# A change to a kernel

A Trainium2 kernel in raw Bass. Each change is traced through the code before it is run; then its result is given, and at the end why.

## The inputs

From the reference program:

~~~python
D_MODEL = 1024
BATCH = 1
SEQ = 1024
DEPTH = 2
N_HEADS = D_MODEL // 128
QK_NOPE_DIM = 64
QK_ROPE_DIM = 32
QK_HEAD_DIM = QK_NOPE_DIM + QK_ROPE_DIM
V_HEAD_DIM = 64
ATTN_WIDTH = N_HEADS * V_HEAD_DIM
Q_LORA_RANK = D_MODEL // 4
KV_LORA_RANK = D_MODEL // 4
ROPE_THETA = 10000.0
Q_BLOCK = 128
FOURIER_WIDTH = D_MODEL // 2
FOURIER_GROUP_DIM = 128
N_FOURIER_GROUPS = FOURIER_WIDTH // FOURIER_GROUP_DIM
N_BRANCHES = 2
NORM_EPS = 1e-6
IN_WIDTH = (Q_LORA_RANK + KV_LORA_RANK + QK_ROPE_DIM + ATTN_WIDTH
            + 2 * FOURIER_WIDTH + N_BRANCHES * D_MODEL)
DEPTH_2 = 1
D_MIX = D_MODEL
ATT_HEADS = 8
ATT_HEAD_DIM = 64
ATT_WIDTH = ATT_HEADS * ATT_HEAD_DIM
KV_LATENT = 128
IDX_HEADS = 8
IDX_DIM = 32
TOPK_MAX = 256
SSM_WIDTH = D_MIX - ATT_WIDTH
GROUP_CH = 16
N_GROUPS = SSM_WIDTH // GROUP_CH
STATE = 64
DT_MIN = 0.001
DT_MAX = 0.1
LN_EPS = 1e-5
RMS_EPS = 1e-6
DEEPNORM_ALPHA = (2 * DEPTH_2) ** 0.25
DEEPNORM_BETA = (8 * DEPTH_2) ** -0.25
def setup_inputs(seed=0):
    out = dict(first_inputs(seed))
    for name, value in second_inputs(seed + 1).items():
        if name != "x":
            out[name + "_2"] = value
    return out
def setup_inputs(seed=0):
    import zlib
    import numpy as np
    out = dict(_drawn_inputs(seed))
    spreads = {}
    factors = {'norm_g': 4.479,
     'q_latent_g': 8.0,
     'kv_latent_g': 8.0,
     'w_uq': 3.597,
     'w_ukv': 3.25,
     'q_head_g': 8.0,
     'k_head_g': 8.0,
     'w_attn_proj': 3.245,
     'b_merge': 8.0,
     'kv_norm_g_2': 8.0,
     'w_uk_2': 3.288,
     'w_uv_2': 2.678,
     'log_dt_2': 64.0,
     'a_re_2': 64.0,
     'a_im_2': 64.0,
     'b_re_2': 64.0,
     'b_im_2': 64.0,
     'c_re_2': 64.0,
     'c_im_2': 64.0,
     'b_glu_2': 64.0,
     'ln_b_2': 5.699}
    for name, (base, spread) in spreads.items():
        noise = np.random.default_rng([zlib.crc32(name.encode()), seed]).standard_normal(out[name].shape)
        drawn = base * np.exp(spread * noise) if base else spread * noise
        out[name] = __import__('jax').numpy.asarray(drawn.astype(out[name].dtype))
    for name, factor in factors.items():
        out[name] = (out[name] * factor).astype(out[name].dtype)
    return out
~~~

## The kernel

This version passes the check below. Parts that the changes do not touch are left out, as marked.

~~~python
from contextlib import ExitStack
import numpy as np
import concourse.bass as bass
from concourse import mybir
ALU = mybir.AluOpType
ACT = mybir.ActivationFunctionType
AX = mybir.AxisListType
F32 = mybir.dt.float32
F32R = mybir.dt.float32r
P = 128
S = 1024
D = 1024
NT = S // P
KD = D // P
L = 2
H = 8
QL = KVL = 256
NOPE, ROPE, VD = 64, 32, 64
QK = NOPE + ROPE
HR = ROPE // 2
AW = H * VD
FW = 512
FG = FW // P
QF = S // 4
# ... lines 25 to 29 left out
UNITS = H * NT
N_ROWS = KD + 4 + 2 * KD
ROUND = [1 + 2 * NT, 2 * NT, 8, NT, 4 * NT, NT + 1, 8, 0, 8, 8, 8 * KD, 2 * NT]
FIXED = [UNITS // 2, 0, UNITS // 2, 0, UNITS + 1, UNITS + 1, H + 1, 4 * H - 2]
CHUNKS = [(3, "c"), (1, "u"), (2, "up"), (1, "dft"), (1, "zf"), (1, "za")]
CHUNKS += [(4, f"gate{m}") for m in range(KD)] + [(1, "out0"), (1, "out1")]
W_SLOTS = 2
C_COLS = QL + KVL + ROPE
# ... lines 38 to 42 left out
CH, NG, NST = 16, 32, 64
SW = CH * NG
CL = 8
NC = S // CL
NPAIR = NG // 2
HP = NPAIR // 4
# ... lines 49 to 53 left out
NIDX = C2_GA - C2_C
# ... lines 55 to 62 left out
SEARCHED = (7, 6, 5)
SEARCH_STEPS = 32
START = [("x", 0)] + [s for t in range(NT - 1) for s in (("x", t + 1), ("c", t))] + [("c", NT - 1)]
X_FIRST = 2
C_PIECES = {(0, 0): 1, (0, 4): 2, (0, 7): 3, (1, 0): 4, (1, 4): 5}
# ... lines 68 to 80 stand in the diff
def y_parts(m):
    return [(0, 8)] if m < 3 else [(0, 2), (m, 8)] if m < 7 else [(7, 8)]
def y_back(m):
    return 2 * max(0, m - 2) + 2 * (m == 7)
class Banks:
    def __init__(self, full, free):
        self.full, self.free = full, free
        self.n = [1] * 8
    def count(self, b):
        return self.n[b]
    def take(self, b):
        self.n[b] += 1
        return self.n[b] - 1
    def skip(self, n):
        for i in range(n):
            self.n[i % 8] += 1
class Steps:
    def __init__(self, eng, sem):
        self.eng, self.sem, self.n = eng, sem, 0
# ... lines 100 to 107 left out
def build(nc, a, out):
    with ExitStack() as ctx:
        def sb(name, shape, dt=F32):
            return ctx.enter_context(nc.sbuf_tensor(name, shape, dt))
        def sb2(name, rounded, shape):
            with nc.sbuf_tensor(name, shape, F32) as plain:
                pass
            return plain, sb(rounded, shape, F32R)
        def sem(name):
            return ctx.enter_context(nc.semaphore(name))
        PS = ctx.enter_context(nc.psum_tensor("PS", [P, 8, 512], F32))
        hT, hHi = sb2("hT", "hHi", [P, KD, S])
        R0, uHi = sb2("R0", "uHi", [P, 8, 1024])
        R1, hLo = sb2("R1", "hLo", [P, 8, 1024])
        R2a, R2aR = sb2("R2a", "R2aR", [P, 4, 1024])
        R2b, R2bR = sb2("R2b", "R2bR", [P, 4, 1024])
        R3a, R3aR = sb2("R3a", "R3aR", [P, 4, 1024])
        R3b, R3bR = sb2("R3b", "R3bR", [P, 4, 1024])
        W, WR = sb2("W", "WR", [P, W_SLOTS, KD * C_COLS])
        identP, identR = sb2("ident", "identR", [P, P])
        ident = identR[:, :].bitcast(F32)
        dft_d = sb("dft_d", [P, 2 * P])
        u_mid = sb("u_mid", [P, FG, P])
        with nc.sbuf_tensor("signs", [P, S], mybir.dt.int8) as signs:
            pass
        rows_cos = sb("rows_cos", [P, 2 * P])
        rows = rows_cos[:, 0:P]
        cosT = rows_cos[:, P:2 * P].rearrange("p (t c) -> p t c", t=NT)
        sinT = sb("sinT", [P, NT, HR])
        eps = sb("eps", [P, 1])
        pT = sb("pT", [P, N_ROWS])
        gq = sb("gq", [P, QK])
        gk = sb("gk", [P, QK])
        ssx = sb("ssx", [P, NT])
        rsx = sb("rsx", [P, NT])
        ssc = sb("ssc", [P, 2 * NT])
        ssh = sb("ssh", [P, 2, NT, H])
        rsh = sb("rsh", [P, 2, NT, H])
        kpe = sb("kpe", [P, NT, ROPE])
        kro = sb("kro", [P, NT, ROPE])
        rt, rtR = sb2("rt", "rtR", [P, 4, NT, HR])
        rtp = sb("rtp", [P, 4, NT, HR])
# ... lines 150 to 155 stand in the diff
        xn = [R2a[:, t, :] if t < 4 else R2b[:, t - 4, :] for t in range(NT)]
        c_tok = R2a[:, :, :].rearrange("p a b -> p (a b)").rearrange("p (t c) -> p t c", t=NT)
        cT = R2b
        uT = R3a
        once = R3b
        cHi, cLo = R2aR, R2bR
        fold = R3a[:, :, :].rearrange("p g (e s) -> p g e s", e=4)
        V = R2a[:, :, :].rearrange("p a b -> p (a b)").rearrange("p (j c) -> p j c", j=NT)
        fT = R3b
        odd = R3a[:, 0:2, :].rearrange("p a b -> p (a b)").rearrange("p (g s) -> p g s", g=FG)
        v_mid = R3a[0:1, 2, 0:512]
        r0 = R0[:, :, :].rearrange("p a b -> p (a b)")
        r1 = R1[:, :, :].rearrange("p a b -> p (a b)")
        q_tok = r0[:, 0:NT * H * QK].rearrange("p (t c) -> p t c", t=NT)
        stage = r0[:, NT * H * QK:NT * H * QK + 2 * NT * P].rearrange("p (s t c) -> p s t c", s=2, t=NT)
        tmp = r0[:, NT * H * QK:NT * H * QK + 1024].rearrange("p (i c) -> p i c", i=2)
        k_tok = r1[:, 0:4096].rearrange("p (t h c) -> p t h c", t=NT, h=H)
        v_tok = r1[:, 4096:8192].rearrange("p (t h c) -> p t h c", t=NT, h=H)
        r2a = R2a[:, :, :].rearrange("p a b -> p (a b)")
        Pb = [R2b[:, 0, :], R2b[:, 1, :]]
        PT = [R2b[:, 2, :], R2b[:, 3, :]]
# ... lines 177 to 182 stand in the diff
        mT = R0
        yLo = [R2aR[:, k, :] for k in range(4)] + [R3bR[:, k, :] for k in range(4)]
        yHi = [R3aR[:, 2 + j, :] if j < 2 else uHi[:, j, :] for j in range(8)]
        hTmp = [uHi[:, k, :] for k in range(KD)]
# ... lines 187 to 191 left out
        cw_q7 = rtR[:, :, :, :].rearrange("p a b c -> p (a b c)")[:, 0:QL + ROPE].unsqueeze(1)
        cw_kv = cw[:, 4096 - KD * KVL:4096].rearrange("p (k c) -> p k c", k=KD)
        cwLo = WR[:, 0, :].rearrange("p (k c) -> p k c", k=KD)
        cwRaw = W[:, 0, :].rearrange("p (k c) -> p k c", k=KD)
        junk = rtp[:, :, :, :].rearrange("p a b c -> p (a b c)")
        wqHi = WR[:, 1, 0:2 * H * QK].rearrange("p (k c) -> p k c", k=2)
        wkvHi = WR[:, 1, 2304:4352].rearrange("p (k c) -> p k c", k=2)
# ... lines 199 to 208 left out
        sg = R3a[:, :, :].rearrange("p a b -> p (a b)").rearrange("p (i c) -> p i c", c=512)
        def flat(t):
            return t[:, :, :].rearrange("p a b -> p (a b)")
        r3a, r3b, r2b, hTf = flat(R3a), flat(R3b), flat(R2b), flat(hT)
# ... lines 213 to 241 left out
            return w[:, 1, 0:4096].rearrange("p (k c) -> p k c", k=4)[:, :, m * P:(m + 1) * P]
        prow = r3b[:, 3328:3712].rearrange("p (i c) -> p i c", i=3)
        lrow = r3b[0:NPAIR, 3712:3714]
        drow = r3b[0:NG, 3716:3716 + CH]
        craw = r3b[:, 0:1024].rearrange("p (i c) -> p i c", i=8)
        lam = r3b[:, 1024:1072].rearrange("p (i q) -> p i q", i=3)
        scr = r3b[:, 1088:1088 + 40 * NPAIR].rearrange("p (i q) -> p i q", i=40)
        CT = flat(u_mid).rearrange("p (i q c) -> p i q c", i=2, q=NPAIR)
        Bb = rt[:, :, :, :].rearrange("p a b c -> p (a b c)").rearrange("p (i q c) -> p i q c", i=2, q=NPAIR)
        Braw = r3b[:, 1728:2240].rearrange("p (i q c) -> p i q c", i=2, q=NPAIR)
        s5c = gk[:, 0:3 * NPAIR].rearrange("p (i q) -> p i q", i=3)
        apow = kpe[:, :, :].rearrange("p a b -> p (a b)").rearrange("p (i q j) -> p i q j", i=2, q=NPAIR)
        def part(t, lo, f, n=1024):
            return t[:, lo + n * (f % 2):lo + n * (f % 2) + n]
        G = [part(r3b, 0, f).rearrange("p (i q j c) -> p i q j c", i=2, q=HP, j=CL) for f in range(2)]
# ... lines 257 to 271 left out
        qT2 = R3a
        wuk = r2b[:, 3072:3584]
        wukT = CT.rearrange("p i q c -> p (i q c)").rearrange("p (m c) -> p m c", m=4)
# ... lines 275 to 283 left out
        ki4Hi = flat(R3bR)[:, 2304:2304 + KD * 4 * ID].rearrange("p (k c) -> p k c", k=KD)
# ... lines 285 to 287 left out
        r0R, r2aR, r2bR, r3aR, r3bR = flat(uHi), flat(R2aR), flat(R2bR), flat(R3aR), flat(R3bR)
# ... lines 289 to 291 left out
        stageT = r0R[:, NT * H * QK:NT * H * QK + 2 * NT * P].rearrange("p (s t c) -> p s t c", s=2, t=NT)
# ... lines 293 to 301 left out
        xres = nc.dram_tensor("xres", (S, D), F32, kind="Internal").ap()
        rsums = nc.dram_tensor("rsums", (H, S), F32, kind="Internal").ap()
        full = [sem(f"bank_full{b}") for b in range(8)]
        free = [sem(f"bank_free{b}") for b in range(8)]
# ... lines 306 to 328 left out
        s_odd = sem("odd_part_copied")
        s_sq = sem("head_squares_ready")
        s_ss = sem("head_sums_ready")
        s_ssall = sem("all_head_sums_ready")
        s_hstd = sem("head_std_ready")
# ... lines 334 to 339 stand in the diff
        s_rsw = sem("sums_written")
        s_bc = sem("sums_spread")
        s_ulo = sem("h_rest_ready_for_u")
        s_uwhi = sem("u_weights_rounded")
        s_uwlo = sem("u_weights_rest_ready")
# ... lines 345 to 414 left out
        def w_tile(eng, l, i, m):
            s = loaded(eng, l, i)
            return W[:, s, 0:4096].rearrange("p (k c) -> p k c", k=8)[:, :, m * P:(m + 1) * P]
# ... lines 418 to 420 left out
        def up_weights(slot):
            return [slot[:, 0:2 * H * QK]] + [slot[:, 2 * H * QK + k * 1024:2 * H * QK + (k + 1) * 1024] for k in range(2)]
        def w_row(eng, l, i, k):
            return W[:, loaded(eng, l, i), k * 512:(k + 1) * 512]
        def unit_weights(eng, l, c):
# ... lines 426 to 428 left out
            return W[:, s, (c % 2) * 1024:(c % 2 + 1) * 1024].rearrange("p (k c) -> p k c", k=8)
        def y_weights(w, l, m, lo, hi):
            return w[:, (6 + m) % W_SLOTS, 2048 + lo * P:2048 + hi * P]
        def y_weights_hi(l, m, lo, hi):
            return WR[:, (6 + m) % W_SLOTS, 3072 + lo * P:3072 + hi * P]
# ... lines 434 to 436 left out
        def key_weights(eng):
            eng.wait_ge(w_in_slot[0], 16 * (L * W_DMAS[0] + 3))
            w = W[:, 0, 0:KD * NIDX].rearrange("p (k c) -> p k c", k=KD)[:, :, NIDX - ID:NIDX]
# ... lines 440 to 443 left out
        def _(pe):
            bk = Banks(full, free)
            pe.wait_ge(s_ident, 17)
            pe.wait_ge(s_init, 3)
            def begin(b):
                pe.wait_ge(free[b], bk.take(b))
                return PS[:, b, :]
            def turn(o, x):
                return pe.transpose(o.bitcast(F32R), x, identR[:, :])
            def weights(l, i):
                s = i % W_SLOTS
                pe.wait_ge(w_in_slot[s], 16 * (l * W_DMAS[s] + sum(n for n, _ in CHUNKS[s:i + 1:W_SLOTS])))
                return W[:, s, :]
# ... lines 457 to 479 left out
            for l in range(L):
                if l == 0:
                    rows_turn(0)
                for i, (what, t) in enumerate(START):
# ... lines 484 to 489 left out
                    for j, (lo, hi) in enumerate(((0, QL + ROPE), (QL + ROPE, C_COLS))):
# ... lines 491 to 507 left out
                for m in range(4):
# ... lines 509 to 512 left out
                    for n in range(2):
                        b = 2 * m + n
                        o = begin(b)
                        ns = slice(n * 512, (n + 1) * 512)
                        for k in range(KD):
                            if m == n == 0:
                                pe.wait_ge(s_ulo, l * KD + k + 1)
                            mm = pe.matmul(o, uwHi[m % 2][:, k, :], uHi[:, k, ns], start=(k == 0), stop=False)
                            if m == n == k == 0:
                                mm.then_inc(w_used[0], 1)
                            mm = pe.matmul(o, uwHi[m % 2][:, k, :], hLo[:, k, ns], start=False, stop=False)
                            if n == k == 0 and m > 0:
                                mm.then_inc(s_uwdone, 1)
                            mm = pe.matmul(o, uwLo[m % 2][:, k, :], uHi[:, k, ns], start=False, stop=(k == 7))
                        mm.then_inc(full[b], 1)
                wqLo = WR[:, 0, 0:2 * H * QK].rearrange("p (k c) -> p k c", k=2)
                wkvLo = WR[:, 0, 2 * H * QK:2 * H * QK + 2048].rearrange("p (k c) -> p k c", k=2)
                for i in range(4 * NT):
                    kv, t, j = i // 16, i % 16 // 2, i % 2
                    w, whi, wlo = ((4 * QK, wqHi, wqLo), (512, wkvHi, wkvLo))[kv]
# ... lines 533 to 536 left out
                    for k in range(2):
                        ch, cl = cHi[:, 2 * kv + k, t * P:(t + 1) * P], cLo[:, 2 * kv + k, t * P:(t + 1) * P]
                        cols = slice(j * w, (j + 1) * w)
# ... lines 540 to 548 left out
                for j in range(NT):
                    o = begin(j % 8)
                    e, s0 = j // 4, (j % 2) * P
                    for g in range(FG):
# ... lines 553 to 559 left out
                for g in range(FG):
                    mm = pe.matmul(o[0:1, g * P:(g + 1) * P], u_mid[:, g, 0:1], dft_d[:, 0:P], start=True, stop=True)
# ... lines 562 to 565 left out
                for g in range(FG):
                    gs = slice(g * P, (g + 1) * P)
# ... lines 568 to 580 left out
                def qk_turn(h, i):
                    pe.wait_ge(s_stage, l * 2 * H + 2 * h + i // 2 + 1)
                    b = turn_bank(h, i)
# ... lines 584 to 590 left out
                def scores(u):
                    h, t = u // NT, u % NT
                    b = 2 * (u % 2)
                    if u < 2:
                        pe.wait_ge(free[b + 1], bk.count(b + 1))
                    begin(b)
                    if t == 0:
                        for i in range(4):
# ... lines 599 to 608 stand in the diff
                    for j in range(2):
                        o = begin(4 + j)
                        for k in range(4):
                            c = 4 * j + k
                            mm = turn(o[:, k * P:(k + 1) * P], PbT[u % 2][:, c * P:(c + 1) * P])
                        mm.then_inc(full[4 + j], 1)
                    pt_count.append((bk.count(4), bk.count(5)))
                def pv_pair(u):
# ... lines 617 to 621 left out
                    at_ = slice((t // 2) * P, (t // 2 + 1) * P)
                    for k in range(NT):
                        for e in range(2):
                            mm = pe.matmul(PS[e * VD:(e + 1) * VD, 6, at_], v_tok[:, k, h, :],
# ... lines 626 to 643 left out
                def unit(c, n, o, last_used=None, part=range(KD)):
                    ns = slice(n * 512, (n + 1) * 512)
                    if n == part[0] == 0:
                        pe.wait_ge(s_wlo, l * N_SPLIT + c + 1)
                    for k in part:
# ... lines 649 to 653 left out
                        hi = hTmp[k][:, ns] if early else hHi[:, k, ns]
# ... lines 655 to 657 left out
                        mm = pe.matmul(o, wHi[c % 2][:, k, :], hLo[:, k, ns], start=False, stop=False)
# ... lines 659 to 675 left out
                for m in range(KD):
# ... lines 677 to 688 left out
                    for br in range(2, 4):
                        for n in range(2):
                            b = 4 * n + br
                            o = begin(b)
                            ns = slice(n * 512, (n + 1) * 512)
                            x = [oT, fT][br - 2]
                            for k in range(4):
                                j = 4 * (br - 2) + k
                                if m <= Y_LAST[j]:
                                    wh = y_weights_hi(l, m, j, j + 1)
                                    mm = pe.matmul(o, wh, yHi[j][:, ns], start=(k == 0), stop=False)
                                    if (br, n, k) == (2, 0, 0):
                                        mm.then_inc(s_wdone, 1)
                                    pe.matmul(o, wh, yLo[j][:, ns], start=False, stop=False)
                                    mm = pe.matmul(o, y_weights(WR, l, m, j, j + 1), yHi[j][:, ns],
                                                   start=False, stop=(k == 3))
                                else:
                                    mm = pe.matmul(o, g[:, 16 + j, :], x[:, k, ns], start=(k == 0), stop=(k == 3))
# ... lines 707 to 709 left out
                for k in range(KD):
                    pe.wait_ge(s_olo, l * 2 * KD + k + 1)
                    pe.wait_ge(s_min, l * KD + k + 1)
                    for t in range(NT):
                        o = begin(t) if k == 0 else PS[:, t, :]
                        ts_ = slice(t * P, (t + 1) * P)
                        mm = pe.matmul(o, mHi[:, k, ts_], woHi[l][k], start=(k == 0), stop=False)
                        if t == k == 0:
                            mm.then_inc(w_used[1], 1)
                        mm = pe.matmul(o, mLo[:, k, ts_], woHi[l][k], start=False, stop=False)
                        if t == 0 and k > 0:
                            mm.then_inc(s_oused, 1)
                        mm = pe.matmul(o, mHi[:, k, ts_], woLo[l][k], start=False, stop=(k == 7))
# ... lines 723 to 725 left out
                for t in range(NT):
# ... lines 727 to 732 left out
                    ts_ = slice(t * P, (t + 1) * P)
                    for k in range(KD):
                        if t == 0:
                            pe.wait_ge(s_olo, l * 2 * KD + KD + k + 1)
                        mm = pe.matmul(o, mHi[:, k, ts_], woHi[l][KD + k], start=(k == 0), stop=False)
# ... lines 738 to 741 left out
                        mm = pe.matmul(o, mLo[:, k, ts_], woHi[l][KD + k], start=False, stop=False)
                        if t == k == 0:
                            mm.then_inc(s_oused, 1)
                        mm = pe.matmul(o, mHi[:, k, ts_], woLo[l][KD + k], start=False, stop=(k == 7))
                    mm.then_inc(full[t], 1)
                    if l == L - 1 and t == 1:
# ... lines 748 to 750 left out
                        for i in range(3):
                            pe.transpose(o[:, i * NPAIR:(i + 1) * NPAIR], prow[0:NPAIR, i, :],
                                         ident[0:NPAIR, 0:NPAIR])
# ... lines 754 to 760 left out
            def weights2(i):
                sl = i % W_SLOTS
                pe.wait_ge(w_in_slot[sl], 16 * (L * W_DMAS[sl] + i // W_SLOTS + (3 if sl == 0 else 1)))
                return W[:, sl, :]
# ... lines 765 to 768 left out
            for m, n, b in IDX_GROUPS:
# ... lines 770 to 772 left out
                for k in range(KD):
                    hi, lo = (qiHi[m][:, k, :], idx_weights(WR, m)[:, k, :]) if m < 2 else (ki4Hi[:, k, :], ki4Lo[:, k, :])
# ... lines 775 to 808 left out
            def s5_kernel(f):
# ... lines 810 to 821 left out
                for k in range(HP):
                    qq = f * HP + k
                    for lo, hi in ((0, CH), (CH, P)):
                        for j, (ct, ca) in enumerate(((CT[:, 0, qq, :], ca_re[p]), (CT[:, 1, qq, :], ca_ni[p]))):
                            for i in range(2):
                                r_ = slice(NST * i, NST * i + NST)
                                c = ct[r_] if lo == 0 else ca[r_, k, 0:CL - 1, :]
                                mm = pe.matmul(PS[0:CH, 2 + i, k * P + lo:k * P + hi], Bb[r_, j, qq, :], c,
# ... lines 830 to 867 left out
            def index_scores(i):
                t, m, n = BATCHES[i]
                w = batch_width(t, n)
                ts_, ks_ = slice(t * P, (t + 1) * P), slice(n * 512, n * 512 + w)
                for j in range(4):
                    begin(j)
                for e, (x, y) in enumerate(((qi_hi, ki_hi), (qi_hi, ki_lo), (qi_lo, ki_hi))):
                    for j in range(4):
                        r_ = slice(ID * j, ID * (j + 1))
                        mm = pe.matmul(PS[:, j, 0:w], x[r_, m, ts_], y[r_, ks_], start=(e == 0), stop=(e == 2))
# ... lines 878 to 881 left out
            for i in range(len(BATCHES)):
                index_scores(i)
                for q in u_steps(i):
                    j, k = q // KD, q % KD
                    o = begin(4 + j % 4) if k == 0 else PS[:, 4 + j % 4, :]
                    mm = pe.matmul(o, xT[:, k, j:S:CL], wu[:, k, :], start=(k == 0), stop=(k == 7))
# ... lines 888 to 937 left out
            for m in range(4):
                pe.wait_ge(s2_gwlo, 2 * m + 2)
                for n in range(2):
                    ns = slice(n * 512, (n + 1) * 512)
                    for br in range(2):
                        b = (4 * m + 2 * n + br) % 8
                        o = begin(b)
                        hi, lo = gluHi[(2 * m + br) % 4], glu_weights(WR, 2 * m + br)
                        for k in range(4):
                            mm = pe.matmul(o, hi[:, k, :], y2Hi[:, k, ns], start=(k == 0), stop=False)
                            if m == n == br == k == 0:
                                mm.then_inc(w_used[0], 1)
                            pe.matmul(o, hi[:, k, :], y2Lo[:, k, ns], start=False, stop=False)
                            mm = pe.matmul(o, lo[:, k, :], y2Hi[:, k, ns], start=False, stop=(k == 3))
# ... lines 952 to 962 left out
            for h in range(H):
                for n in range(2):
# ... lines 965 to 967 left out
                    marks["ql", h, n] = bk.count(b)
                    r_ = slice(VD * (h % 2), VD * (h % 2) + VD)
# ... lines 970 to 973 left out
            def scores2(u):
# ... lines 975 to 982 left out
                for n in range((w + 511) // 512):
                    mm = pe.matmul(PS[:, b + n, 0:min(512, w - 512 * n)], qlT[:, h, t * P:(t + 1) * P],
# ... lines 985 to 1022 left out
            def out_half(t, n, half):
# ... lines 1024 to 1027 left out
                wo = k_of(weights2(6 + n)) if t == half == 0 else k_of(W[:, n, :])
                o = begin(6 + n) if half == 0 else PS[:, 6 + n, :]
# ... lines 1030 to 1051 left out
            last = slice((NT - 1) * P, NT * P)
            def last_ssm(n, k0):
                o = begin(n) if k0 == 4 else PS[:, n, :]
                for k in (k0, k0 + 1):
                    pe.matmul(o, mix[:, k, last], k_of(W[:, n, :])[:, k, :], start=(k == 4), stop=False)
            def last_att(n):
                for k in range(4):
                    mm = pe.matmul(PS[:, n, :], mix[:, k, last], k_of(W[:, n, :])[:, k, :], start=False, stop=(k == 3))
# ... lines 1060 to 1071 left out
        def _(sp):
            sp.dma_start(identP[:, :], a["c_ident"]).then_inc(s_ident, 16)
            def tables_in():
                sp.dma_start(dft_d[:, :], a["c_dft_d"]).then_inc(s_const, 16)
                sp.dma_start(cosT[:, :, :], a["c_cos"].rearrange("(t p) c -> p t c", p=P)).then_inc(s_const, 16)
                sp.dma_start(sinT[:, :, :], a["c_sin"].rearrange("(t p) c -> p t c", p=P)).then_inc(s_const, 16)
            def parameters(l):
                for dst, name, n in [(0, "norm_g", KD), (KD, "q_latent_g", 2), (KD + 2, "kv_latent_g", 2)]:
                    sp.dma_start(rows[dst:dst + n, :], a[name][l].rearrange("(k p) -> k p", p=P)).then_inc(s_par, 16)
                sp.dma_start(rows[KD + 4:N_ROWS, :],
                             a["b_merge"][l].rearrange("b (k p) -> (b k) p", p=P)).then_inc(s_par, 16)
            def gains(l):
                sp.dma_start(gq[:, :], a["q_head_g"][l].partition_broadcast(P)).then_inc(s_gain, 16)
                sp.dma_start(gk[:, :], a["k_head_g"][l].partition_broadcast(P)).then_inc(s_gain, 16)
            def chunk(l, i):
# ... lines 1087 to 1091 left out
                sp.wait_ge(w_used[s], takes)
                slot = W[:, s, 0:4096]
                k512 = slot.rearrange("p (k c) -> p k c", k=8)
                def load(dst, src):
                    sp.dma_start(dst, src).then_inc(w_in_slot[s], 16)
                def win(c0, w=512):
                    return a["w_in"][l, :, c0:c0 + w].rearrange("(k p) c -> p k c", p=P)
                if name == "c":
                    c = W[:, s, :].rearrange("p (k c) -> p k c", k=8)
# ... lines 1101 to 1105 left out
                elif name == "up":
                    load(slot[:, 0:2 * H * QK].rearrange("p (k c) -> p k c", k=2),
                         a["w_uq"][l].rearrange("(k p) c -> p k c", p=P))
                    load(slot[:, 2 * H * QK:2 * H * QK + 2048].rearrange("p (k c) -> p k c", k=2),
                         a["w_ukv"][l].rearrange("(k p) c -> p k c", p=P))
                elif name == "dft":
                    load(W[:, s, 0:KD * DF].rearrange("p (k c) -> p k c", k=8),
# ... lines 1113 to 1120 left out
                    load(g[:, 0:8, :], win(C_GA + m, P))
                    load(g[:, 8:16, :], win(C_GF + m, P))
                    load(g[:, 16:20, :], a["w_attn_proj"][l, :, m:m + P].rearrange("(k p) c -> p k c", p=P))
                    load(g[:, 20:24, :], a["w_fourier_proj"][l, :, m:m + P].rearrange("(k p) c -> p k c", p=P))
# ... lines 1125 to 1130 stand in the diff
                chunk(l, 0)
                if l == 0:
                    for t in range(X_FIRST, NT):
                        sp.dma_start(x1[:, t, :], a["x"][0, t * P:(t + 1) * P, :]).then_inc(s_xin[t], 16)
                    gains(0)
                    tables_in()
                chunk(l, 1)
                for t in range(NT):
                    sp.wait_ge(s_xin[t], 16)
                sp.wait_ge(s_xnew, l + 1)
# ... lines 1141 to 1146 stand in the diff
                sp.dma_start(rsums.rearrange("h (t p) -> (h t) p", p=P), rsT).then_inc(s_rsw, 16)
                sp.wait_ge(s_rsw, 16 * l + 16)
                for h in range(H):
                    r_ = slice(VD * (h % 2), VD * (h % 2) + VD)
                    sp.dma_start(sums_bc[r_, h // 2, :], rsums[h].partition_broadcast(VD)).then_inc(s_bc, 16)
# ... lines 1152 to 1156 left out
                sp.wait_ge(s_xsave, l * 16 + 16)
                sp.dma_start(x1[:, :, :], xres.rearrange("(t p) d -> p t d", p=P)).then_inc(s_xback, 16)
            def small(dst, src, q):
                sp.dma_start(dst, src).then_inc(q, 16)
            def load2(i, srcs):
                sl = i % W_SLOTS
                sp.wait_ge(w_used[sl], 1 + L * W_TAKES[sl] + i // W_SLOTS)
                for dst, src in srcs(W[:, sl, 0:4096]):
                    sp.dma_start(dst, src).then_inc(w_in_slot[sl], 16)
# ... lines 1166 to 1168 left out
            def idx_cols(slot):
                dst = slot[:, 0:KD * NIDX].rearrange("p (k c) -> p k c", k=KD)
                parts, at_ = [], 0
                for c0, w in ((0, KVC), (KVC + IH * ID + ID, IH), (KVC, IH * ID + ID)):
                    parts.append((dst[:, :, at_:at_ + w], a["w_in_2"][0, :, C2_C + c0:C2_C + c0 + w]
                                  .rearrange("(k p) c -> p k c", p=P)))
                    at_ += w
# ... lines 1176 to 1178 left out
            for i, n in enumerate(["a_re_2", "a_im_2"]):
                small(prow[0:NPAIR, 1 + i, :], a[n][0].rearrange("(q h) p -> q (h p)", h=2), s2_rows)
# ... lines 1181 to 1184 left out
            for i, n in enumerate(["c_re_2", "c_im_2"]):
# ... lines 1186 to 1188 left out
            for i, n in enumerate(["b_re_2", "b_im_2"]):
                small(Braw[:, i], a[n][0].rearrange("(q h) p c -> (h p) q c", h=2), s2_par)
            load2(1, cols(C2_U, SW))
            for t in range(NT):
                sp.wait_ge(free[t], marks["out", L - 1, t])
                small(xres[t * P:(t + 1) * P, :], x1[:, t, :], s_xin[t])
            load2(2, cols(C2_GA, AW))
            for f in range(4):
                if f == 2:
                    load2(3, cols(C2_GS, SW))
                if f >= 2:
                    sp.wait_ge(full[7], marks["y", f - 2])
                sp.wait_ge(s2_K, f + 1)
                for j in range(CL):
                    sp.dma_start(TT[f % 2][j * CH:(j + 1) * CH, :, j * CH:P], K16[f % 2][:, :, 0:(CL - j) * CH]
# ... lines 1204 to 1207 left out
            sp.wait_ge(full[7], marks["y", 3])
# ... lines 1209 to 1213 left out
            sp.wait_ge(full[0], marks["qlat"])
            small(lng, a["ln_g_2"][0].partition_broadcast(P), s2_ln)
            small(lnb, a["ln_b_2"][0].partition_broadcast(P), s2_ln)
            for t in range(NT):
                sp.wait_ge(s_xin[t], 32)
            for t in range(NT):
                if t >= 2:
                    sp.wait_ge(s2_od[t % 2], 16 * (t // 2))
                small(xt[t % 2], xres[t * P:(t + 1) * P, :], s2_xt[t % 2])
                if t >= 1:
                    sp.wait_ge(s2_o, t)
                    small(out[0, (t - 1) * P:t * P, :], xt[(t - 1) % 2], s2_od[(t - 1) % 2])
            for n in range(2):
                sp.wait_ge(s2_o, NT + n)
                ns = slice(n * 512, (n + 1) * 512)
                small(out[0, (NT - 1) * P:, ns], xt[(NT - 1) % 2][:, ns], s2_od[(NT - 1) % 2])
            for i in range(2):
                sp.wait_ge(s2_od[i], 16 * (NT // 2 + i))
        @block.scalar
        def _(act):
            bk = Banks(full, free)
# ... lines 1235 to 1240 left out
            def arrive(b):
                act.wait_ge(full[b], bk.take(b) + 1)
                return PS[:, b, :]
            for l in range(L):
# ... lines 1245 to 1250 left out
                def round_tile(t, b):
                    for x in b:
                        act.wait_ge(free[x], bk.count(x))
                    ts_ = slice(t * P, (t + 1) * P)
                    act.activation(uHi[:, :, ts_], hT[:, :, ts_], ACT.Copy).then_inc(s_xhi, 1)
# ... lines 1256 to 1259 left out
                def round_up_weights():
                    s = loaded(act, l, 2)
                    act.wait_ge(s_uwlo, l * 4 + 4)
                    for raw, hi in zip(up_weights(W[:, s, :]), (WR[:, 1, 0:2 * H * QK], wkvHi[:, 0, :], wkvHi[:, 1, :])):
# ... lines 1264 to 1272 left out
                for i, (what, t) in enumerate(START):
# ... lines 1274 to 1315 left out
                for i in range(4 * NT):
# ... lines 1317 to 1320 left out
                    if kv:
                        act.activation(tmp[:, i % 2, 0:4 * NOPE].rearrange("p (h c) -> p h c", h=4),
                                       o.rearrange("p (h c) -> p h c", h=4)[:, :, 0:NOPE], ACT.Square
                                       ).then_inc(s_sq, 1)
                        continue
                    sq = act.activation(tmp[:, i % 2, 0:4 * QK], o[:, 0:4 * QK], ACT.Square)
                    sq.then_inc(s_sq, 1)
                    if j == 0:
                        act.activation(q_tok[:, t, 0:4 * QK], o[:, 0:4 * QK], ACT.Copy).then_inc(free[i % 8], 1)
# ... lines 1330 to 1333 left out
                act.activation(rsh[:, :, :, :], ssh[:, :, :, :], ACT.Sqrt, bias=eps[:, :], scale=1.0 / QK
# ... lines 1335 to 1337 left out
                for g in range(FG):
                    o = arrive(g)
                    act.activation(odd[:, g, 1:QF], o[:, DF:512], ACT.Copy)
                    act.activation(fT[:, g, 0:S // 2 + 1:S // 2], o[:, 0:DF:QF], ACT.Copy)
                    o = arrive(4 + g)
                    act.activation(odd[:, g, QF:512], o[:, QF:512], ACT.Copy).then_inc(s_odd, 1)
                def qk_copy(h, i):
                    o = arrive(turn_bank(h, i))
                    dst = qkT[h % 2][i // 2]
                    act.activation(dst[:, (i % 2) * 512:(i % 2 + 1) * 512], o, ACT.Copy
# ... lines 1348 to 1360 left out
                for u in range(UNITS + 1):
# ... lines 1362 to 1368 left out
                    if u < UNITS:
# ... lines 1370 to 1372 left out
                        act.activation(Pb[u % 2], PS[:, b:b + 2, :].rearrange("p a c -> p (a c)"), ACT.Exp,
# ... lines 1374 to 1412 left out
                for m in range(KD):
                    loaded(act, l, 6 + m)
                    act.activation(y_weights_hi(l, m, 0, 8), y_weights(W, l, m, 0, 8), ACT.Copy).then_inc(s_ywhi, 1)
# ... lines 1416 to 1456 left out
            for m in range(2):
                act.activation(qiHi[m], idx_weights(W, m), ACT.Copy).then_inc(s2_ihi, 1)
# ... lines 1459 to 1471 left out
            for m, n, b in IDX_EVICT:
                ns = slice(n * 512, (n + 1) * 512)
# ... lines 1474 to 1476 left out
                act.activation(qi_hi[:, m, ns] if m < 2 else ki_hi[:, ns], o, ACT.Copy).then_inc(s2_qk, 1)
# ... lines 1478 to 1485 left out
            for i, b in enumerate((7, 0)):
                o = arrive(b).rearrange("p (q h c) -> p q h c", q=NPAIR, h=2)
                act.activation(CT[0:NST, i], o[0:NST, :, 0, :], ACT.Copy, scale=1.0 - 2 * i)
                act.activation(CT[NST:P, i], o[NST:P, :, 1, :], ACT.Copy, scale=1.0 - 2 * i).then_inc(free[b], 1)
# ... lines 1490 to 1590 left out
            for i in range(CL):
                o = arrive(i)
                act.activation(yT[:, :, i:S:CL], o.rearrange("p (k c) -> p k c", k=4), ACT.Copy).then_inc(free[i], 1)
            def glu_round(i):
                act.activation(gluHi[i % 4], glu_weights(W, i), ACT.Copy).then_inc(s2_gwhi, 1)
# ... lines 1596 to 1679 left out
        def _(dve):
# ... lines 1681 to 1686 left out
            dve.memset(u_mid[:, :, :], 0.0).then_inc(s_init, 1)
# ... lines 1688 to 1708 left out
            def tile_rest(l, t):
                dve.wait_ge(s_xhi, l * NT + t + 1)
                ts_ = slice(t * P, (t + 1) * P)
# ... lines 1712 to 1842 left out
            for l in range(L):
# ... lines 1844 to 1921 left out
                for i in range(4 * NT):
# ... lines 1923 to 1934 left out
                    if kv:
                        dve.tensor_copy(v_tok[:, t, h0:h0 + 4, :], o4[:, :, NOPE:]).then_inc(free[b], 1)
                    elif j == 1:
                        dve.tensor_copy(q_tok[:, t, 4 * QK:8 * QK], o[:, 0:4 * QK]).then_inc(free[b], 1)
# ... lines 1939 to 1959 left out
                for g in range(FG):
                    bk.take(g)
                    bk.take(4 + g)
                    dve.wait_ge(s_odd, l * FG + g + 1)
# ... lines 1964 to 1966 left out
                    dve.tensor_tensor(fT[:, g, S - 2:h2:-2], ev, oe, ALU.subtract).then_inc(free[g], 1)
                    dve.tensor_tensor(fT[:, g, 1:h2:2], od, oo, ALU.add)
                    dve.tensor_tensor(fT[:, g, S - 1:h2:-2], od, oo, ALU.subtract).then_inc(free[4 + g], 1)
                def head_out(h):
# ... lines 1971 to 1973 left out
                    dst = oT[VD * (h % 2):VD * (h % 2) + VD, h // 2, :].rearrange("p (a e c) -> p e a c", e=2, c=P)
                    dve.tensor_copy(dst[:, 0], o[0:VD, :].rearrange("p (a c) -> p a c", c=P))
                    dve.tensor_copy(dst[:, 1], o[VD:P, :].rearrange("p (a c) -> p a c", c=P)).then_inc(free[6], 1)
                def qk_rest(h, i):
                    b = turn_bank(h, i)
                    o = arrive(b)
                    at_ = slice((i % 2) * 512, (i % 2 + 1) * 512)
                    dve.wait_ge(s_qkT, l * 4 * H + 4 * h + i + 1)
                    dve.tensor_tensor(qkT_lo[h % 2][i // 2][:, at_], o,
                                      qkT[h % 2][i // 2][:, at_].bitcast(F32), ALU.subtract).then_inc(free[b], 1)
# ... lines 1984 to 1990 left out
                for u in range(UNITS + 1):
# ... lines 1992 to 2000 left out
                    if u >= 1:
                        if u % 2 == 1:
                            arrive(5)
                            bk.take(4)
                            dve.tensor_copy(PT[0][:, 0:512], PS[:, 4, :]).then_inc(free[4], 1)
                            dve.tensor_copy(PT[0][:, 512:1024], PS[:, 5, :]).then_inc(free[5], 1)
# ... lines 2007 to 2048 left out
                def whole(j, n):
                    ns = slice(n * 512, (n + 1) * 512)
# ... lines 2051 to 2105 left out
                for t in range(NT):
                    add_out(1, t)
                    if l == L - 1:
                        if t == 0:
                            dve.wait_ge(s2_rows, 16 * 7)
                            dve.tensor_copy(prow[0:NPAIR, 0, :].rearrange("q (h p) -> q h p", h=2),
                                            lrow.unsqueeze(2).broadcast_to([NPAIR, 2, NST])).then_inc(s2_ld, 1)
# ... lines 2113 to 2170 left out
            for i, (m, n, b) in enumerate(IDX_EVICT):
                ns = slice(n * 512, (n + 1) * 512)
# ... lines 2173 to 2190 left out
            for i, (t, m, n) in enumerate(BATCHES):
                w = batch_width(t, n)
                for j in range(4):
# ... lines 2194 to 2196 left out
                    src, dst = rl[r % 4][:, 0:w], sel[t][:, n * 512:n * 512 + w]
                    wt = wtok[:, t, 4 * m + j:4 * m + j + 1]
                    if m == j == 0:
                        dve.tensor_scalar(dst, src, wt, None, ALU.mult).then_inc(s2_acc, 1)
# ... lines 2201 to 2308 left out
            for h in range(H):
                b = (2 + 2 * h) % 8
                dve.wait_ge(full[b], marks["ql", h, 1])
# ... lines 2312 to 2422 left out
        def _(pool):
# ... lines 2424 to 2428 left out
            for l in range(L):
# ... lines 2430 to 2439 left out
                pool.tensor_copy(u_mid[:, :, 0:1], once[:, :, QF:QF + 1]).then_inc(s_fold, 1)
# ... lines 2441 to 2522 left out
            def skip(f):
                p = f % 2
                if f >= 1:
                    pool.wait_ge(s2_K, f)
                pool.wait_ge(free[3], marks["kernel", f])
                gs = slice(2 * HP * f, 2 * HP * (f + 1))
                st.link(pool.tensor_tensor(dtmp, ident[0:CH, 0:CH].unsqueeze(1).broadcast_to([CH, 2 * HP, CH]),
                                           DT[:, gs].unsqueeze(2).broadcast_to([CH, 2 * HP, CH]), ALU.mult))
                add(K16[p][:, :, 0:CH], K16[p][:, :, 0:CH], dtmp).then_inc(s2_K, 1)
# ... lines 2532 to 2687 left out
~~~

## The check

Each version is built for the chip and then run in the instruction-level simulator with its race detector on. The run must end, and the outputs must be finite and agree with the reference within bounds. A version can fail by a data race, a semaphore race, a deadlock, NaN or inf, wrong values, a read of memory that it has not written, or a refusal by the build. The simulator fills memory that was never written with NaN and refuses most reads of bytes that still belong to an earlier tile.

## Change 1, to the kernel above

~~~diff
--- before.py
+++ after.py
@@ -68,13 +68,16 @@
 def start_banks(i):
     return (1 + 2 * i) % 8, (2 + 2 * i) % 8
 def qk_steps(h):
-    return [1, 2, 3, 5] if h == 1 else [NT * (h - 1) + n for n in (-1, 1, 3, 5)]
+    return [1, 2, 3, 4] if h == 1 else [NT * (h - 1) + n for n in (-1, 1, 2, 3)]
 QK_TURNS = {u: (h, i) for h in range(1, H) for i, u in enumerate(qk_steps(h))}
 H_ROUND = {50: (0, 1), 52: (2, 3), 54: (4, 5), 56: (6,), 58: (7,)}
 H_REST = {56: 0, 58: 1, 60: 2, 62: 3}
 X1_BANK = [0, 2, 4, 0, 2, 4, 6, 0]
 IDX_GROUPS = [(0, 0, 2), (1, 0, 4), (2, 0, 6), (2, 1, 7), (0, 1, 3), (1, 1, 5)]
 IDX_EVICT = [(2, 0, 6), (2, 1, 7), (0, 0, 2), (1, 0, 4), (0, 1, 3), (1, 1, 5)]
+MOVES = 11
+def c_rows(h, n):
+    return slice(64 * (h % 2) + 32 * n, 64 * (h % 2) + 32 * n + 32)
 def turn_bank(h, i):
     return 4 + i if h == 0 else 7
 Y_LAST = [6, 6, 2, 3, 4, 5, 6, 7]
@@ -150,6 +153,8 @@
         negm = sb("negm", [P, UNITS])
         sums = sb("sums", [P, 2 * UNITS])
         rsum, rinv = sums[:, 0:UNITS], sums[:, UNITS:2 * UNITS]
+        qC_in, qC = sb2("q_rope", "q_ropeR", [P, S])
+        kC_in, kC = sb2("k_rope_rest", "k_rope_restR", [P, 512])
         mark = sb("mark", [P, 1])
         epsl = sb("epsl", [P, 1])
         x1 = R1
@@ -177,6 +182,8 @@
         qkT = [[R3aR[:, i, :], R3aR[:, 2 + i, :]] for i in range(2)]
         qk_lo = WR[:, 1, 0:4096].rearrange("p (i s) -> p i s", i=4)
         qkT_lo = [[qk_lo[:, i, :], qk_lo[:, 2 + i, :]] for i in range(2)]
+        qk_hi_in = [R3a[:, i, :] for i in range(4)]
+        qk_lo_in = W[:, 1, 0:4096].rearrange("p (i s) -> p i s", i=4)
         oT = R2a
         rsT = rows[UNITS:P, :]
         sums_bc = R3a
@@ -334,6 +341,7 @@
         s_hrs = sem("head_rstd_ready")
         s_stage = sem("qk_staged")
         s_qkT = sem("qkT_rounded")
+        s_moved = sem("qk_rows_moved")
         s_nm = sem("neg_max_ready")
         s_o = sem("head_output_ready")
         s_rsT = sem("sums_turned")
@@ -599,10 +607,22 @@
                             if h == 0 or i == 3:
                                 pe.wait_ge(free[4 + i], bk.count(4 + i))
                     (qh, kh), (ql, kl) = qkT[h % 2], qkT_lo[h % 2]
-                    for n in range(2):
-                        for i, (x, y) in enumerate(((qh, kh), (qh, kl), (ql, kh))):
-                            mm = pe.matmul(PS[:, b + n, :], x[:, t * P:(t + 1) * P],
-                                           y[:, n * 512:(n + 1) * 512], start=(i == 0), stop=(i == 2))
+                    ts_ = slice(t * P, (t + 1) * P)
+                    if h == 0:
+                        for n in range(2):
+                            for i, (x, y) in enumerate(((qh, kh), (qh, kl), (ql, kh))):
+                                mm = pe.matmul(PS[:, b + n, :], x[:, ts_],
+                                               y[:, n * 512:(n + 1) * 512], start=(i == 0), stop=(i == 2))
+                    else:
+                        if t == 0:
+                            pe.wait_ge(s_moved, 16 * MOVES * (l * (H - 1) + h))
+                        for i, (x, y) in enumerate(((qh, kh), (ql, kl))):
+                            for n in range(2):
+                                pe.matmul(PS[:, b + n, :], x[:, ts_], y[:, n * 512:(n + 1) * 512],
+                                          start=(i == 0), stop=False)
+                        for n in range(2):
+                            r = c_rows(h, n)
+                            mm = pe.matmul(PS[:, b + n, :], qC[r, ts_], kC[r, :], start=False, stop=True)
                     mm.then_inc(full[b], 1)
                 def p_turn(u):
                     pe.wait_ge(free[2 * (u % 2)], bk.count(2 * (u % 2)))
@@ -1125,6 +1145,29 @@
                 else:
                     n0 = 512 * int(name[3])
                     load(k512, a["w_out"][l, :, n0:n0 + 512].rearrange("(k p) c -> p k c", p=P))
+            bk = Banks(full, free)
+            def move_rows(l, h):
+                qh, kh = qk_hi_in[h % 2], qk_hi_in[2 + h % 2]
+                ql, kl = qk_lo_in[:, h % 2, :], qk_lo_in[:, 2 + h % 2, :]
+                moved = MOVES * (l * (H - 1) + h - 1)
+                bk.take(7)
+                bk.take(7)
+                sp.wait_ge(free[7], bk.count(7))
+                sp.dma_start(qh[QK:P, :], ql[NOPE:QK, :]).then_inc(s_moved, 16)
+                for n in range(2):
+                    sp.dma_start(qC_in[c_rows(h, n), :], qh[NOPE:QK, :]).then_inc(s_moved, 16)
+                sp.wait_ge(s_moved, 16 * (moved + 3))
+                sp.dma_start(ql[NOPE:P, :], ql[0:NOPE, :]).then_inc(s_moved, 16)
+                sp.wait_ge(s_moved, 16 * (moved + 4))
+                sp.dma_start(ql[0:NOPE, :], qh[0:NOPE, :]).then_inc(s_moved, 16)
+                for n in range(2):
+                    ns = slice(512 * n, 512 * n + 512)
+                    bk.take(7)
+                    sp.wait_ge(free[7], bk.count(7))
+                    sp.dma_start(kh[QK:P, ns], kh[NOPE:QK, ns]).then_inc(s_moved, 16)
+                    sp.dma_start(kC_in[c_rows(h, n), :], kl[NOPE:QK, ns]).then_inc(s_moved, 16)
+                    sp.wait_ge(s_moved, 16 * (moved + 7 + 3 * n))
+                    sp.dma_start(kl[NOPE:P, ns], kh[0:NOPE, ns]).then_inc(s_moved, 16)
             sp.wait_ge(s_init, 3)
             parameters(0)
             for l in range(L):
@@ -1141,6 +1184,14 @@
                 sp.dma_start(xres.rearrange("(t p) d -> p t d", p=P), x1[:, :, :]).then_inc(s_xsave, 16)
                 for i in range(2, 5):
                     chunk(l, i)
+                for n in ROUND[:7]:
+                    bk.skip(n)
+                for h in range(1, H):
+                    move_rows(l, h)
+                for b, n in enumerate(FIXED):
+                    bk.n[b] += n - (4 * (H - 1) if b == 7 else 0)
+                for n in ROUND[7:]:
+                    bk.skip(n)
                 sp.wait_ge(s_o, l + 1)
                 chunk(l, 5)
                 sp.wait_ge(s_rsT, l + 1)
~~~

### Trace

1. Hunks in order.
 - `qk_steps`: the turns of head h move from offsets (-1,1,3,5) to (-1,1,2,3), and for h=1 from [1,2,3,5] to [1,2,3,4]. Bank 7 is affected.
 - `MOVES = 11` and `c_rows(h, n)`: 32-row slices at 64*(h%2)+32*n.
 - New SBUF pairs `qC_in/qC` [128,1024] and `kC_in/kC` [128,512]: 4096+2048 bytes per partition.
 - Plain aliases `qk_hi_in` (R3a) and `qk_lo_in` (W slot 1).
 - Semaphore `s_moved`.
 - `scores`: for h≥1, four K=128 matmuls plus two K=32 matmuls instead of six.
 - SP: `move_rows`, and a `Banks` counter with skips.

2. Number of DMAs in `move_rows`. Before the loop: one (qh upper), two (qC), one (ql shift), one (ql top) = 5. Each n adds kh upper, kC and kl shift = 3, so 5+6 = 11 = `MOVES`. The waits: moved+3 after the first three, moved+4 after the fourth. For n=0 the wait is moved+7 after 5+2 = 7 issued; for n=1 it is moved+10 after 5+3+2 = 10 issued. Every wait asks for all that was issued so far on `s_moved`, so no partial completions of a later DMA can satisfy it. The PE waits for 16*11*(l*7+h); for l=0, h=1 that is 176, all eleven. For l=1, h=1 it is 16*11*8, matching moved = 11*7 plus 11. The counts close.

3. What the rows hold. q rows after the turn: 0..95 = QK, with 0:64 nope and 64:96 rope, in `qkT`. Target contraction: qh·kh + qh·kl + ql·kh over 96 rows. After the moves:
 - qh[96:128] = ql[64:96] (rope rest).
 - kh[96:128] = kh[64:96].
 First matmul: qh·kh over rows 0..95, plus ql_rope·kh_rope. Correct.
 - ql[64:128] = ql[0:64]; ql[0:64] = qh[0:64]; kl[0:64] stays kl nope; kl[64:128] = kh[0:64].
 Second matmul: qh_nope·kl_nope + ql_nope·kh_nope. Correct.
 Third: qC = qh rope, kC = kl rope, 32 rows: qh_rope·kl_rope. The sum holds all three products once.

4. Order inside the q moves. `ql[NOPE:P] <- ql[0:NOPE]` overwrites rows 64..95, which the first DMA read; the wait at moved+3 covers it. `ql[0:NOPE] <- qh` overwrites the source of the fourth; moved+4 covers it. For k, `kl[NOPE:P, ns] <- kh[0:NOPE, ns]` overwrites kl[64:96], which the kC DMA read; moved+7+3n covers it. The source and destination rows in ql are disjoint, 0..63 against 64..127. Closed by those waits.

5. Are all 128 rows of `qkT` written by the copy beforehand? `qk_copy` prints `act.activation(dst[:, ...], o, ACT.Copy`, a whole-partition form, and `qk_rest` also writes `qkT_lo[...][:, at_]` with full partitions. `stage` is `t c` with c = P, 128 columns, so rows 96..127 are rewritten per head. DVE's write to `qkT_lo` ends with `then_inc(free[b], 1)`, and DVE first waits on `s_qkT`, so the free of bank 7 covers both engines' writes. SP waits on `free[7]`, and hence sees q hi, q lo.

6. Bank 7's count on SP. Turns i=0,1 are q (i//2 = 0), i=2,3 are k. `bk.take(7)` twice and then a wait of count(7). `n` starts at 1; in the PE, `begin` waits on free[b] ≥ the old n. With n=1 the first begin waits for free ≥ 1, which indicates that free starts with an initial increment, or that x banks are freed otherwise; in `arrive`, `full[b]` is awaited at take+1, i.e. n+1 = 2 for the first use. For a first use u, free after use is n+1. After `take` count = n+1, so `wait_ge(free, count)` means all takes so far are freed. The formula matches `pe.wait_ge(free[x], bk.count(x))`, which waits for previous uses to be freed.

7. Do the skips put SP at the right base? `ROUND` has 12 entries: [17,16,8,8,32,9,8,0,8,8,64,16]. Skips distribute each over banks starting at 0. `ROUND[:7]` covers start 17, 16, the u phase 8, 8, up 32, V 9, `odd` 8. The PE order printed: start (17 and 16), u (m 0..3, n 0..1, 8 groups), 8 for NT, 32 for 4*NT... The phases before head turns run `4 * NT`, then `for j in range(NT)` with an extra o (NT+1 = 9), then 8 for `odd`; all seven precede `qk_turn`. Then FIXED: bank 7 gets 4*H-2 = 30 uses in the attention phase. Head 0 uses banks 4..7 once each: one use of bank 7 by head 0 (`turn_bank(0,3) = 7`). Heads 1..7 give 4*7 = 28. So 28+1 = 29, leaving one more use of bank 7 out of 30.

8. Where does that other use stand, before or after head 1's turns? And head 0's i=3 take of bank 7 comes before head 1. SP's `move_rows(l, 1)` takes two from the base after ROUND[:7], with no take for head 0's turn. Question: is SP one use behind? With base B uses of bank 7 done, head 0's i=3 is use B+1, head 1's turn 0 is B+2, turn 1 is B+3. SP's two takes wait for B+2, which only covers head 1's turn 0. The total on SP after heads is corrected by `FIXED` minus 28, giving +2 afterwards. So SP counts head 0's turn after the heads. Unless ROUND[:7] already includes it: the last 8 in ROUND[:7] must then be tested.

9. Test of that count. ROUND entries against printed phases: 17 = start (1+2*NT: rows_turn(0) plus 16 c parts); 2*NT = 16; 8; NT; 4*NT; NT+1; 8; 0; 8; 8; 8*KD; 2*NT. From the PE, `START` has 16 steps: eight x and eight c. x tiles use `start_banks(i)`, two banks each, and c steps two banks each, 16 steps × 2 = 32, plus rows: 33 = 17+16. Then u: 8. Next NT = 8: cT turns, in unseen lines. Then 32 up. Then NT+1 = 9 for V (8 plus the `o[0:1]` middle). Then 8 for `odd` and `fT`: g in 4, banks g and 4+g, as `arrive(g)`, `arrive(4 + g)`. So the seven entries are used up before head 0's turns. But FIXED may hold head 0 in banks 4..7: bank 4 and 5 have UNITS+1 = 65 = 64 for p_turn halves... PT uses 4 and 5 per unit: 64, plus 1 for head 0's turn. Bank 6 has H+1 = 9: eight head outputs plus one for head 0's turn. Bank 7: 30 = 1 for head 0, 28 for later heads, and one more (rsT turn).

10. So head 0's i=3 use is in FIXED, not ROUND[:7]. Check on the second half of the count: the printed SP code adds `n - 28` = 2 for bank 7 afterwards, consistent with head 0's being counted too late. Yet consider `n = [1]*8` and the zero point: the PE's first `begin` waits free ≥ 1 where no use preceded. The `arrive` form asks for `full` ≥ n+1 = 2, so n is one on both sides before the first use: a common offset, which leaves "count after take = last use freed" intact. The offset does not absorb head 0's use.

11. Consequence by numbers, layer 0. Bank 7 in `ROUND[:7]`: 2+2+1+1+4+1+1 = 12, so n = 13 on SP. PE: head 0's i=3 takes 13 and its free is 14; head 1 turn 0 (u=1) frees 15; turn 1 (u=2) frees 16; turn 2 (u=3) 17; turn 3 (u=4) 18. SP: two takes, wait free[7] ≥ 15. That is met once turn 0 is freed. SP then reads `ql[NOPE:QK, :]` and `qh[NOPE:QK, :]` over all 1024 columns, but columns 512..1023 come from turn 1, which ACT and DVE write on the way to 16. The n=0 wait is 16, though k columns 0..511 need 17; n=1 waits 17 and needs 18. By head 7, turn 1 is free 40, and SP's wait is 39. The lag stays one.

12. Does another wait close it? In `move_rows` the other waits are only on `s_moved`, SP's own DMAs. Before it stand `chunk(l, 4)`'s `w_used` wait and the loads, which concern earlier phases. So no printed line orders head 1's turn 1 writes before SP's reads. The write `qh[QK:P, :]` also overlaps the ACT copy's `dst[:, 512:1024]` rows.

13. Remaining places. `kC`, `qC` rows at 0/32/64/96 are legal row tiles per the Trainium skill's tile positions, and both operands start at the same rows. The plain and F32R names share bytes, so moved fp32 bits are already rounded values. Row reuse at h+2 follows PE scores of head h, whose wait on `s_moved` also puts head h's moves before later ones. The two K=32 matmuls go to different banks, b and b+1. The 6 KiB of growth meets a total that cannot be formed. Earlier turn steps (2,3) still sit before the next head's first unit at offset 8.

14. Weighing. The lag of one in bank 7's count is certain on every layer and head: SP's DMAs are unordered against ACT's and DVE's writes of the second half. The race detector would see this first; wrong scores would be the further effect. A hang is unlikely, since the waits are too low rather than too high. The forecast is a data race, the chief doubt being the left-out lines that set the bank counts.

Verdict before the run: it fails with a data race (chance of passing: 13 in 100).

### Result

The version was refused by the build.

~~~text
AssertionError: ran out of SBUF while allocating tensor q_rope (dt.float32[128, 1024]); need 4096B, have 64B (base=229280, top=229344)
  line 2736, in kernel: build(nc, a, out)
  line 156, in build: qC_in, qC = sb2("q_rope", "q_ropeR", [P, S])
  line 116, in sb2: with nc.sbuf_tensor(name, shape, F32) as plain:
~~~

## Trying a fix

The message belongs to `q_rope`: [128, 1024] fp32 needs 4096 B per partition, and 64 B lie between base 229280 and top 229344. `k_rope_rest` would need 2048 B more. Both `sb2` lines are new, and R0 to R3b and both W slots are already laid out. A repair needs the same nine 32-row products without new storage. Rows 96..127 of the four existing buffers suffice: qh·kl with kh rows 0..31 appended, ql·kh with kh rows 32..63 appended (qh rows beside them), then a K=32 product of qh and kh at rows 64..95. That keeps four full and two short matmuls. Steps 8 to 11 also found that SP omits head 0's use of bank 7, so it is counted before the moves.

~~~diff
--- before.py
+++ after.py
@@ -76,7 +76,5 @@
 IDX_GROUPS = [(0, 0, 2), (1, 0, 4), (2, 0, 6), (2, 1, 7), (0, 1, 3), (1, 1, 5)]
 IDX_EVICT = [(2, 0, 6), (2, 1, 7), (0, 0, 2), (1, 0, 4), (0, 1, 3), (1, 1, 5)]
-MOVES = 11
-def c_rows(h, n):
-    return slice(64 * (h % 2) + 32 * n, 64 * (h % 2) + 32 * n + 32)
+MOVES = 6
 def turn_bank(h, i):
     return 4 + i if h == 0 else 7
@@ -154,6 +152,4 @@
         sums = sb("sums", [P, 2 * UNITS])
         rsum, rinv = sums[:, 0:UNITS], sums[:, UNITS:2 * UNITS]
-        qC_in, qC = sb2("q_rope", "q_ropeR", [P, S])
-        kC_in, kC = sb2("k_rope_rest", "k_rope_restR", [P, 512])
         mark = sb("mark", [P, 1])
         epsl = sb("epsl", [P, 1])
@@ -617,11 +613,11 @@
                         if t == 0:
                             pe.wait_ge(s_moved, 16 * MOVES * (l * (H - 1) + h))
-                        for i, (x, y) in enumerate(((qh, kh), (ql, kl))):
+                        for i, (x, y) in enumerate(((qh, kl), (ql, kh))):
                             for n in range(2):
                                 pe.matmul(PS[:, b + n, :], x[:, ts_], y[:, n * 512:(n + 1) * 512],
                                           start=(i == 0), stop=False)
                         for n in range(2):
-                            r = c_rows(h, n)
-                            mm = pe.matmul(PS[:, b + n, :], qC[r, ts_], kC[r, :], start=False, stop=True)
+                            mm = pe.matmul(PS[:, b + n, :], qh[NOPE:QK, ts_],
+                                           kh[NOPE:QK, n * 512:(n + 1) * 512], start=False, stop=True)
                     mm.then_inc(full[b], 1)
                 def p_turn(u):
@@ -1150,23 +1146,15 @@
                 qh, kh = qk_hi_in[h % 2], qk_hi_in[2 + h % 2]
                 ql, kl = qk_lo_in[:, h % 2, :], qk_lo_in[:, 2 + h % 2, :]
-                moved = MOVES * (l * (H - 1) + h - 1)
                 bk.take(7)
                 bk.take(7)
                 sp.wait_ge(free[7], bk.count(7))
-                sp.dma_start(qh[QK:P, :], ql[NOPE:QK, :]).then_inc(s_moved, 16)
-                for n in range(2):
-                    sp.dma_start(qC_in[c_rows(h, n), :], qh[NOPE:QK, :]).then_inc(s_moved, 16)
-                sp.wait_ge(s_moved, 16 * (moved + 3))
-                sp.dma_start(ql[NOPE:P, :], ql[0:NOPE, :]).then_inc(s_moved, 16)
-                sp.wait_ge(s_moved, 16 * (moved + 4))
-                sp.dma_start(ql[0:NOPE, :], qh[0:NOPE, :]).then_inc(s_moved, 16)
+                sp.dma_start(qh[QK:P, :], qh[0:ROPE, :]).then_inc(s_moved, 16)
+                sp.dma_start(ql[QK:P, :], qh[ROPE:NOPE, :]).then_inc(s_moved, 16)
                 for n in range(2):
                     ns = slice(512 * n, 512 * n + 512)
                     bk.take(7)
                     sp.wait_ge(free[7], bk.count(7))
-                    sp.dma_start(kh[QK:P, ns], kh[NOPE:QK, ns]).then_inc(s_moved, 16)
-                    sp.dma_start(kC_in[c_rows(h, n), :], kl[NOPE:QK, ns]).then_inc(s_moved, 16)
-                    sp.wait_ge(s_moved, 16 * (moved + 7 + 3 * n))
-                    sp.dma_start(kl[NOPE:P, ns], kh[0:NOPE, ns]).then_inc(s_moved, 16)
+                    sp.dma_start(kl[QK:P, ns], kh[0:ROPE, ns]).then_inc(s_moved, 16)
+                    sp.dma_start(kh[QK:P, ns], kh[ROPE:NOPE, ns]).then_inc(s_moved, 16)
             sp.wait_ge(s_init, 3)
             parameters(0)
@@ -1187,8 +1175,9 @@
                 for n in ROUND[:7]:
                     bk.skip(n)
+                bk.take(7)
                 for h in range(1, H):
                     move_rows(l, h)
                 for b, n in enumerate(FIXED):
-                    bk.n[b] += n - (4 * (H - 1) if b == 7 else 0)
+                    bk.n[b] += n - (4 * (H - 1) + 1 if b == 7 else 0)
                 for n in ROUND[7:]:
                     bk.skip(n)
~~~

No SBUF is added, so allocation returns to the old total. Each head issues two q and four k moves, six in all, matching `MOVES`. They read rows 0..63 and write rows 96..127, so they need no waits between them. With head 0 counted, SP's waits on bank 7 cover turns 1, 2 and 3 exactly. The remaining risks are the left-out staging code, which may not suit the earlier turns, and the one further use in `FIXED[7]`, likely after the heads. Chance of passing: 73 in 100.

The patched version read memory that it had not written, or went out of bounds.

~~~text
RuntimeError: Attempt to read data for sbuf tensor R3a (id: 16) accessed memory that's potentially conflicting with
  - R3aR (line 112, 
~~~

### A second try, on top of the first

The first fault is gone: the allocation passes, and another fault that it hid now shows. The message is cut after `R3aR (line 112,`, so the reading instruction is not shown. It says that bytes read under the name R3a are still held by R3aR. `qk_copy` writes the high parts through `qkT`, views of R3aR, and `move_rows` likely makes the refused read, through the change's `qk_hi_in`, views of R3a. `qk_lo_in` makes the same slip: W is named where `qk_rest` wrote through WR. PE would then also read under R3aR and WR what was moved in under R3a and W. Shared bytes do not make the two names one tensor. Both sides of each move have to use the rounded tensors, viewed as F32 by `bitcast(F32)`, as `qk_rest` already reads `qkT`.

~~~diff
--- before.py
+++ after.py
@@ -179,6 +179,6 @@
         qk_lo = WR[:, 1, 0:4096].rearrange("p (i s) -> p i s", i=4)
         qkT_lo = [[qk_lo[:, i, :], qk_lo[:, 2 + i, :]] for i in range(2)]
-        qk_hi_in = [R3a[:, i, :] for i in range(4)]
-        qk_lo_in = W[:, 1, 0:4096].rearrange("p (i s) -> p i s", i=4)
+        qk_hi_in = [R3aR[:, i, :].bitcast(F32) for i in range(4)]
+        qk_lo_in = [qk_lo[:, i, :].bitcast(F32) for i in range(4)]
         oT = R2a
         rsT = rows[UNITS:P, :]
@@ -1145,5 +1145,5 @@
             def move_rows(l, h):
                 qh, kh = qk_hi_in[h % 2], qk_hi_in[2 + h % 2]
-                ql, kl = qk_lo_in[:, h % 2, :], qk_lo_in[:, 2 + h % 2, :]
+                ql, kl = qk_lo_in[h % 2], qk_lo_in[2 + h % 2]
                 bk.take(7)
                 bk.take(7)
~~~

The moves now read and write R3aR and WR, the same tensors that ACT, DVE and PE use, so no read crosses between names. F32 on both sides keeps each move a plain copy without a cast, and the copied bits were already rounded. Counts and space stay as they are. A new risk is that the build may want matmul inputs written as F32R; the earlier turns beside the left-out staging, and the bank base, remain untested. Chance of passing: 74 in 100.

The patched version passed the check.

The run confirms that the patched version fits in SBUF, that its values agree and that no race is found; it was not run on a chip. The space fault is cured: the two allocations are gone. The `bitcast(F32)` hunk names the same bytes differently and changes no transfer, so it only satisfies the simulator's rule about names. The bank 7 correction was not tested alone. Given up are the separate row groups of the two K=32 products, both now at rows 64..95. That the further use in `FIXED[7]` comes after the heads remains a guess at left-out lines.

## Why change 1 failed

Everything that `build` keeps allocated must fit in the partition together with the 16 KiB descriptor reserve that the SBUF page of the Trainium skill gives. Before the change the same allocations left just enough room for `mark` and `epsl`.

The second fault has its own rule: the simulator ties bytes to the tensor that wrote them, so a move must read them through that tensor; here `bitcast(F32)` views it as F32 so that the move stays a plain copy. Before the change, `qk_rest` and PE kept to the rounded names.

On a chip. The build refuses this version, so no program exists and nothing reaches a chip.

The trace in hindsight. Step 13 went wrong: "The 6 KiB of growth meets a total that cannot be formed." It was assumed without adding. Every `sb` and `sb2` call ahead of the new pair stands in the printed `build`, with its shape, and the constants give each size. The unpadded sum is 212724 bytes per partition; with the 16 KiB descriptor reserve it is 229108, so 268 bytes of the 224 KiB are left before padding, far below 6144. A refusal by the build comes before any race can be seen, so step 14's ranking fell with it.

Step 13 also noted "The plain and F32R names share bytes" and asked only whether the bits were rounded, not whether a read under the other name is allowed. The first try kept those names, and its run stopped there.

The lag of one on bank 7 in steps 8 to 11 recounts correctly: 12 uses, and SP waits for 15 where 16 is needed. No run shows that race, since the build stopped first. The patched version does not have it: it adds `bk.take(7)` before the heads and subtracts `4 * (H - 1) + 1`.

To carry over. When a change adds SBUF tensors to a kernel whose allocations are printed, sum them in bytes per partition with the 16 KiB descriptor reserve before tracing any order, because a few KiB can exceed what is left. Then check that each new read uses the tensor name that wrote the bytes.
